# A change to a kernel

A Trainium2 kernel in raw Bass. Each change is traced through the code before it is run; then its result is given, and at the end why.

## The inputs

From the reference program:

~~~python
D_MODEL = 1024
BATCH = 1
SEQ = 256
DEPTH = 1
MEM_LEN = 256
MEM_HEADS = 4
MEM_HEAD_DIM = D_MODEL // MEM_HEADS
A_HEADS = 8
A_HEAD_DIM = 64
A_WIDTH = A_HEADS * A_HEAD_DIM
MOBA_BLOCK = 256
MOBA_TOPK = 3
B_HEADS = 4
B_QK_DIM = 64
B_V_DIM = 2 * B_QK_DIM
B_QK_WIDTH = B_HEADS * 2 * B_QK_DIM
B_WIDTH = B_HEADS * B_V_DIM
MIX_WIDTH = A_WIDTH + B_WIDTH
IN_WIDTH = 3 * A_WIDTH + 2 * B_QK_WIDTH + B_WIDTH
IN_SPLITS = [A_WIDTH, 2 * A_WIDTH, 3 * A_WIDTH, 3 * A_WIDTH + B_QK_WIDTH, 3 * A_WIDTH + 2 * B_QK_WIDTH]
N_ATT_HEADS = A_HEADS + B_HEADS
REL_BUCKETS = 32
REL_MAX_DIST = 128
D_FF = -(-8 * D_MODEL // (3 * 256)) * 256
Q_BLOCK = 128
EPS = 1e-6
NEG_INF = -1e30
DEPTH_2 = 2
N_A = DEPTH_2 // 2
N_B = DEPTH_2 - N_A
N_MEM = 256
HEAD_DIM = 64
RWKV_HEADS = 12
RWKV_DIM = RWKV_HEADS * HEAD_DIM
MEM_DIM = MEM_HEADS * HEAD_DIM
MIX_WIDTH_2 = RWKV_DIM + MEM_DIM
DECAY_LORA = 64
AAA_LORA = 64
MV_LORA = 32
GATE_LORA = 128
A_IN = RWKV_IN + MEM_DIM
MLA_HEADS = 12
def setup_inputs(seed=0):
    out = dict(first_inputs(seed))
    for name, value in second_inputs(seed + 1).items():
        if name != "x":
            out[name + "_2"] = value
    return out
def setup_inputs(seed=0):
    import zlib
    import numpy as np
    out = dict(_drawn_inputs(seed))
    spreads = {}
    factors = {'moba_out_g': 3.377,
     'diff_subln_g': 3.821,
     'cross_norm_g': 8.0,
     'mem_norm_g': 8.0,
     'ffn_norm_g': 3.448,
     'mem_norm_g_2': 8.0,
     'a_norm1_g_2': 2.951,
     'a_aaa_bias_2': 3.092,
     'a_lnx_g_2': 6.161,
     'a_lnx_b_2': 4.619,
     'a_norm2_g_2': 3.496,
     'kv_norm_g_2': 8.0,
     'kv_latent_g_2': 8.0,
     'b_norm1_g_2': 8.0,
     'b_q_norm_g_2': 8.0,
     'b_norm2_g_2': 4.796,
     'final_norm_g_2': 2.857}
    for name, (base, spread) in spreads.items():
        noise = np.random.default_rng([zlib.crc32(name.encode()), seed]).standard_normal(out[name].shape)
        drawn = base * np.exp(spread * noise) if base else spread * noise
        out[name] = __import__('jax').numpy.asarray(drawn.astype(out[name].dtype))
    for name, factor in factors.items():
        out[name] = (out[name] * factor).astype(out[name].dtype)
    return out
~~~

## The kernel

This version passes the check below. Parts that the changes do not touch are left out, as marked.

~~~python
import math
import numpy as np
import concourse.bass as bass
from concourse import mybir
F32 = mybir.dt.float32
F32R = mybir.dt.float32r
I32 = mybir.dt.int32
ACT = mybir.ActivationFunctionType
ALU = mybir.AluOpType
AX = mybir.AxisListType
P = 128
S = 256
# ... lines 13 to 25 left out
A_HEADS, B_HEADS, MEM_HEADS, RW_HEADS, MLA_HEADS = 8, 4, 4, 12, 12
RW = RW_HEADS * 64
RWB = RW // P
C = 64
NC = S // C
LEVELS = 5
SHB = 20
QK = 96
# ... lines 34 to 36 left out
class Signal:
    def __init__(self, nc, name, step=1, **stages):
        self.sem, self.step = nc.alloc_semaphore(name), step
        self.first, self.count, at = {}, stages, 0
        for stage, n in stages.items():
            self.first[stage] = at
            at += n
    def at(self, stage, n):
        assert 0 <= n < self.count[stage], (stage, n)
        return self.sem, self.step * (self.first[stage] + n + 1)
    def all(self, stage):
        return self.at(stage, self.count[stage] - 1)
# ... lines 49 to 51 left out
    def at(self, chain, n):
        return self.chains[chain].at("all", n)
    def all(self, chain):
        return self.chains[chain].all("all")
    def of(self, chain):
        return self.chains[chain].sem
class Steps:
    def __init__(self, nc, engine, name):
        self.engine, self.sem, self.n = engine, nc.alloc_semaphore(name), 0
# ... lines 61 to 64 left out
    def so_far(self):
        return self.sem, self.n
JOBS = {}
# ... lines 68 to 81 left out
AIN_PAIRS = (((18, 19), (20, 21)), ((6, 7), (8, 9)), ((10, 11), (12, 13)), ((0, 1), (2, 3)), ((4, 5),), ((14, 15), (16, 17)))
# ... lines 83 to 101 left out
def schedule():
    units, of = [], {}
    for name, job in JOBS.items():
        of[name] = []
        if len(job) == 2:
            gate_up, down = job
# ... lines 108 to 127 left out
SHIFTED = [b for pairs in AIN_PAIRS for pair in pairs for b in pair if b < SHB]
# ... lines 129 to 148 left out
class Kernel:
# ... lines 150 to 155 left out
    def signals(self):
        nc = self.nc
        att = ATTENTIONS
        heads = {n: a[0] * a[1] for n, a in att.items()}
# ... lines 160 to 215 left out
        self.blocks = Signal(nc, "channel_blocks_made", **{n: (3 if n[:2] == "ff" else 0 if n == "ain4" else 1)
                                                           for n in JOBS if n in RESIDUAL or n in BY_CHANNELS or n[:3] == "ain"})
# ... lines 218 to 220 left out
        self.raw_made = Signal(nc, "raw_channels", ain=11)
# ... lines 222 to 234 left out
        self.exped = Signal(nc, "exps", **heads)
# ... lines 236 to 244 left out
        self.rw_signals()
    def rw_signals(self):
        nc = self.nc
# ... lines 248 to 254 stand in the diff
        self.dve_once = Signal(nc, "dve_made", neg=1, mixcols=1, table=1, lam=3, masks=6, cols=3, scans=6, nrm=2,
                               kkn=6, kn=1, lrk=1, sf=1, r=2, rk=1, rest=2, angle=1, half=1,
                               k_turned=2, q_turned=6)
# ... lines 258 to 263 stand in the diff
        self.xt_p = ChainSignal(nc, "inverse_ts_made", both)
        self.xt_v = ChainSignal(nc, "inverse_ts_added", both)
        self.x_v = ChainSignal(nc, "inverses_turned", both)
        self.kb_p = Signal(nc, "key_rows_turned", chunk=2 * (NC - 1))
        self.kb_a = Signal(nc, "key_rows_kept", chunk=2 * (NC - 1))
        self.rhs_p = ChainSignal(nc, "rhs_made", NC)
        self.rhs_a = ChainSignal(nc, "rhs_kept", NC)
        self.av_p = Signal(nc, "rhs_of_values_made", chunk=2 * (NC - 1))
        self.u_p = ChainSignal(nc, "u_made", NC)
        self.u_a = ChainSignal(nc, "u_kept", NC)
# ... lines 274 to 289 left out
    def work(self, name, kb, shape, dtype=F32):
        size = 4 * int(np.prod(shape[1:]))
        assert kb * KB + size <= self.arena_size, (name, kb * KB + size, self.arena_size)
        return self.nc.alloc_sbuf_tensor_at(name, shape, dtype, offset=int(self.arena + kb * KB))
    def memory(self):
# ... lines 295 to 301 left out
        at = nc.sbuf_base + (-nc.sbuf_base) % 64
# ... lines 303 to 306 left out
        def in_channels(name, kb, shape):
            return nc.alloc_sbuf_tensor_at(name, shape, F32, offset=int(at + kb * KB))
# ... lines 309 to 311 left out
        self.ones, self.mean_col = self.sb("ones", [P, P]), self.sb("mean_column", [P, 2])
        self.ch_ms, self.ch_rstd = self.sb("channel_mean_squares", [P, 8, 4]), self.sb("channel_inverse_rms", [P, 8, 4])
        self.ident, self.minus_half = self.sb("ident", [P, P]), self.sb("minus_half", [P, 16])
# ... lines 315 to 318 left out
        self.masks = self.sb("chunk_masks", [P, 8, C], mybir.dt.bfloat16)
        self.head_of = self.sb("head_of", [P, RWB, RW_HEADS])
        self.same_head, self.centring = self.sb("same_head", [P, P]), self.sb("centring", [P, P])
# ... lines 322 to 329 left out
        work = self.work
# ... lines 331 to 334 left out
        self.bank = [nc.alloc_psum_tensor(f"bank{b}", [P, 512], F32)[:, :] for b in range(8)]
# ... lines 336 to 368 left out
        self.gate_up, self.head_of_t = work("gate_up", 83, [P, RW]), work("head_of_t", 87, [RW_HEADS, RW])
        self.raw = [g[:, 0:2 * S].rearrange("p (k t) -> p k t", k=2) for g in self.gains]
        self.sh, self.qmT = work("shifted", 48, [P, SHB, S]), work("memory_queries", 94, [P, 2, S])
        self.kk, self.lr = work("removal_key", 68, [P, RWB, S]), work("learning_rate", 74, [P, RWB, S])
        self.cs, self.sig = work("cumulated", 8, [P, RWB, NC, C + 1]), work("decay_sigmoid", 14.125, [P, RWB, NC, C + 1])
# ... lines 374 to 380 stand in the diff
        self.vu = work("v_and_u", 84.5, [P, NC, RW])
        self.g_places = [(h, n, work(f"chunk_products_{h}", kb, [P, n, NC, 2 * C])) for h, n, kb in ((0, 6, 68), (6, 3, 14), (9, 3, 48))]
        self.g = [g[:, i, :, :] for _, n, g in self.g_places for i in range(n)]
        self.kb = [work("key_rows_0", 54, [P, RW]), work("key_rows_1", 57, [P, RW]), in_channels("key_rows_2", 12.25, [P, RW])]
        self.xt = work("inverse_t", 8, [P, NT, RW_HEADS, C])
        self.xi = [work(f"inverse_{q}", 20.25 + 1.5 * q, [P, 6, C]) for q in range(2)]
        self.w = [work(f"step_{q}", 1.5 * q, [P, 6, C]) for q in range(2)]
        self.rhs, self.state = work("rhs", 44, [P, 2, RWB, C]), work("state", 80, [P, NC, RWB, C])
# ... lines 389 to 394 left out
        self.causal = work("causal", 0, [P, 384])
# ... lines 396 to 422 left out
    def turned_blocks(self, stage, n):
        m = TURNS[stage][n][2]
        blocks = self.bank[self.turn_bank(stage, n)][:, 0:m * P].rearrange("p (k t) -> p k t", k=m)
# ... lines 426 to 446 left out
    def attention(self, tag):
        n, step, bias = ATTENTIONS[tag]
        spans = (P, S) if bias else (S, S)
        dv = {"b": P, "c": 256}.get(tag, 64)
        return n, step, spans, (0, spans[0]), sum(spans), dv
# ... lines 452 to 478 left out
        at, w = {"a": (0, 64), "b": (512, P), "c": (0, 256), "l": (0, 64)}.get(tag, (RW, 64))
# ... lines 480 to 496 left out
    def latent_heads(self, n):
        which, pair, _ = LATENT_TURNS[n]
        return (self.k96 if which == "k" else self.q96)[:, 2 * pair:2 * pair + 2, :]
    def scale_of(self, tag):
# ... lines 501 to 506 stand in the diff
COL_OF, ROWS_LOADED = {}, 0
for _n, _w in (("a_shift_mu_2", SHB * P), ("a_decay_bias_2", RW), ("a_aaa_bias_2", RW), ("a_k_k_2", RW), ("a_k_a_2", RW),
               ("a_r_k_2", RW), ("a_lnx_g_2", RW), ("a_lnx_b_2", RW)):
    COL_OF[_n] = ROWS_LOADED
    ROWS_LOADED += _w // P
def recurrence_order():
    order = []
    for level in range(1, LEVELS + 1):
        order += [("first", 0, level), ("first", 1, level)]
        order += [("rows", 2 * level - 4, 0)] if 2 <= level < 4 else []
# ... lines 517 to 524 left out
    for level in range(1, LEVELS + 1):
# ... lines 526 to 539 left out
def tensor_program(k):
    nc, PE, bank, ident = k.nc, k.nc.tensor, k.bank, k.ident[:, :]
    def matmul(out, lhs, rhs, start, stop):
        return nc.tensor.matmul(out, lhs, rhs, start=start, stop=stop)
# ... lines 544 to 547 left out
        for sem, value in after:
# ... lines 549 to 566 left out
    def product(name, i, x, turned=None, split=None):
        u, k0, n = k.of[name][i]
        _, _, _, _, _, width, pitch = k.units[u]
        banks, first, final = JOBS[name][4], i == 0, i == len(k.of[name]) - 1
# ... lines 571 to 588 left out
    def first_pass(n, kks, p_, x, start=False, final=False):
        low, w = PASSES[p_]
        for m_ in range(4):
# ... lines 592 to 596 left out
            if final and m_ == 1:
                m.then_inc(k.blocks.sem, 1)
# ... lines 599 to 629 left out
    def channel_product(name, i, x, turned=None, split=None, between=None):
        u, k0, n = k.of[name][i]
        _, _, _, _, _, width, pitch = k.units[u]
        first, final, tiles = i == 0, i == len(k.of[name]) - 1, width // P
# ... lines 634 to 667 left out
    def heads_turned(stage, blocks, banks=(4, 5, 6, 7), freed=()):
# ... lines 669 to 677 left out
    def attention(tag, between=None, after=0):
# ... lines 679 to 925 left out
        for sem, value in freed:
# ... lines 927 to 956 left out
    def way_out(kk, blocks, first=False, final=False):
        i, at = divmod(kk, 4)
# ... lines 959 to 1049 left out
def recurrence_tensor(k, matmul, heads_turned, attention, way_part, projection):
    nc, PE, bank, ident = k.nc, k.nc.tensor, k.bank, k.ident[:, :]
    sh, ar, bk = k.sh, k.ar, k.bk
    def decays_and_rates(m_):
        for b in range(2 * m_, 2 * m_ + 2) if m_ < 3 else ():
            if b == 0:
                PE.wait_ge(k.io_lora, 64)
                PE.wait_ge(*k.r_kept.all("n1"))
                PE.wait_ge(*k.shifted.at("sh", SHIFTED.index(18)))
# ... lines 1059 to 1061 left out
            matmul(bank[4 + b % 2][:, 0:S], k.decay_up[0:64, b * P:(b + 1) * P], sh[0:64, 18, :], True,
                   True).then_inc(k.pe_once.sem, 1)
            matmul(bank[6 + b % 2][:, 0:S], k.aaa_up[64:P, b * P:(b + 1) * P], sh[64:P, 18, :], True,
                   True).then_inc(k.pe_once.sem, 1)
    def squares_and_gates(m_):
        if m_ == 0:
# ... lines 1068 to 1072 left out
            m.then_inc(k.pe_once.sem, 1)
        else:
# ... lines 1075 to 1080 left out
            m.then_inc(k.pe_once.sem, 1)
# ... lines 1082 to 1085 left out
    def norms(m_):
# ... lines 1087 to 1089 left out
        for n in range(3):
# ... lines 1091 to 1094 left out
            m.then_inc(k.pe_once.sem, 1)
    projection(4, 0, norms)
    PE.wait_ge(*k.dve_once.all("kkn"))
    def beside_m0(i):
        if i < 2:
# ... lines 1100 to 1119 stand in the diff
                m = matmul(bank[4 + (h + q) % 4][:, c * P:(c + 1) * P], bk[r0:r0 + 64, h // 2, c, :], ar[r0:r0 + 64, h // 2, c, :], c == 0,
                           c == NC - 1)
# ... lines 1122 to 1127 stand in the diff
            q, m, h0 = n % 2, n // 2, 6 * (n % 2)
            at = LEVELS * m + level - 1
            PE.wait_ge(*k.x_v.at(f"q{q}", at))
            for j in range(6):
                for e in range(2):
                    c, side = 2 * m + e, removal_side(e)
                    mm = matmul(bank[2 * q][side, j * C:(j + 1) * C], k.g[h0 + j][side, c, 0:C], k.xi[q][side, j, :], j == 0, j == 5)
            mm.then_inc(k.w_p.of(f"q{q}"), 1)
        elif piece == "second":
            q, m, h0 = n % 2, n // 2, 6 * (n % 2)
            at = LEVELS * m + level - 1
            PE.wait_ge(*k.w_v.at(f"q{q}", at))
            for j in range(6):
                for e in range(2):
                    side = removal_side(e)
                    mm = matmul(bank[2 * q + 1][side, j * C:(j + 1) * C], k.w[q][side, j, :], k.xt[side, m, h0 + j, :], j == 0, j == 5)
            mm.then_inc(k.xt_p.of(f"q{q}"), 1)
        elif piece == "rows":
            if n == 0:
# ... lines 1147 to 1153 stand in the diff
            for i, b in enumerate(blocks):
                mm = matmul(bank[6 + n % 2][:, i * P:(i + 1) * P], sh[:, 2 * RWB + b, tok * P:(tok + 1) * P], k.centring[:, :],
# ... lines 1156 to 1162 stand in the diff
                mm.then_inc(k.kb_p.sem, 1)
        elif piece in ("values", "rhs"):
            rows = key_side(n)
            if piece == "values" or n == 0:
                if n == 0:
                    PE.wait_ge(*k.kb_a.all("chunk"))
# ... lines 1169 to 1179 left out
            else:
                PE.wait_ge(*k.av_p.at("chunk", 2 * n - 1))
                PE.wait_ge(*k.st_v.at("chunk", n - 1))
# ... lines 1183 to 1201 left out
        elif piece == "state":
            if n:
                PE.wait_ge(*k.st_v.at("chunk", n - 1))
# ... lines 1205 to 1213 left out
        elif piece == "before":
            if n == 0:
                PE.wait_ge(*k.kb_a.all("chunk"))
            elif n == 1:
                PE.wait_ge(*k.ln_a.at("chunk", 0))
# ... lines 1219 to 1221 left out
            if n:
                PE.wait_ge(*k.st_v.at("chunk", n - 1))
                for b in range(RWB):
                    for q in range(2):
                        r0 = 64 * q
# ... lines 1227 to 1232 stand in the diff
                for q in range(2):
                    h, o = 2 * b + q, bank[Y_BANK[n]][64 * q:64 * q + 64, b * C:(b + 1) * C]
                    mm = matmul(o, k.vu[:, n, h * C:(h + 1) * C], k.g[h][:, n, C:2 * C], n == 0 and b == 0, b == RWB - 1)
            mm.then_inc(k.y_p.sem, 1)
        elif piece == "memory":
            PE.wait_ge(*k.ln_a.at("chunk", 1))
            for j in range(2):
                for tok in range(NT):
                    mm = nc.tensor.transpose(bank[7][:, (2 * j + tok) * P:(2 * j + tok + 1) * P], k.xn[:, tok, RW + j * P:RW + (j + 1) * P],
                                             ident)
            mm.then_inc(k.m_p.sem, 1)
        elif piece == "variance":
            PE.wait_ge(*k.sq_a.at("chunk", n))
            if n < 2:
                PE.wait_ge(*k.t_v.at("chunk", n))
            matmul(bank[VARIANCE_BANK[n]][:, 0:RWB * C], k.same_head[:, :], k.ysq[n % 2], True,
                   True).then_inc(k.var_p.sem, 1)
        elif piece == "way":
# ... lines 1251 to 1254 left out
            else:
                way_part("aout0", 0, (1, 2, 3), (2, 3), True)
                PE.wait_ge(*k.ln_a.at("chunk", 3))
                way_part("aout1", 0, range(4), (2, 3), True)
def vector_program(k):
    nc, V, bank = k.nc, k.nc.vector, k.bank
# ... lines 1261 to 1292 left out
    def gained(stage, n, rows):
        tok, k0, m = TURNS[stage][n]
        V.wait_ge(*k.turned.at(stage, n))
        V.tensor_tensor(rows[:, k0:k0 + m, tok * P:(tok + 1) * P],
                        bank[k.turn_bank(stage, n)][:, 0:m * P].rearrange("p (k t) -> p k t", k=m),
                        k.gain_cols(stage)[:, k0:k0 + m].unsqueeze(2).to_broadcast((P, m, P)), ALU.mult).then_inc(k.x_gained.sem, 1)
# ... lines 1299 to 1326 left out
    def heads_kept(name):
        for n in range(2) if name[:2] == "in" else (1,):
            V.wait_ge(*((k.used, k.of[name][-1][0] + 1) if n else k.blocks.at(name, 0)))
            made = k.product_bank(name, n).rearrange("p (k t) -> p k t", k=2)
            if name[:2] == "in":
                V.wait_ge(*k.r_kept.all("mix"))
                heads, R = k.job_heads(name, n), k.R[:, 0:1, :].to_broadcast((P, 2, S))
                if int(name[2]) % 3 == 0:
                    heads, made, R = backwards(heads), by_tile(made), by_tile(R)
# ... lines 1336 to 1345 left out
        V.scalar_tensor_tensor(out=low[:, b, :], in0=k.x[:, b, :], scalar=k.split_gain(stage, part, b), in1=hi[:, b, :].bitcast(F32),
                               op0=ALU.mult, op1=ALU.subtract).then_inc(k.x_lo.sem, 1)
# ... lines 1348 to 1385 left out
    def attention(tag, between=None, finish=None):
# ... lines 1387 to 1504 left out
    V.tensor_reduce(out=k.lamb[:, 0:2], in_=k.lprod[:, :, :], axis=AX.X, op=ALU.add).then_inc(k.dve_once.sem, 1)
# ... lines 1506 to 1574 left out
    def feed_forward(n):
        name, stage = f"ff{n}", f"ffn{n}"
        R = k.R[:, 0:1, :].to_broadcast((P, 2, S))
# ... lines 1578 to 1614 left out
        V.scalar_tensor_tensor(out=k.x[:, b, :], in0=k.x[:, b, :], scalar=k.gain_cols("final", b), in1=k.R[:, 0, :], op0=ALU.mult,
                               op1=ALU.mult).then_inc(k.x1.sem, 1)
# ... lines 1617 to 1630 left out
        k.dve.mark(V.scalar_tensor_tensor(out=red, in0=around, scalar=-part, in1=src, op0=ALU.mult, op1=ALU.add))
# ... lines 1632 to 1660 left out
    def rotate(src, heads, stage, part=0):
# ... lines 1662 to 1675 left out
    queries = k.qr[:, :, :].rearrange("p t (h d) -> p t h d", d=QK)
# ... lines 1677 to 1745 left out
    for half in range(2):
# ... lines 1747 to 1754 left out
def recurrence_vector(k, attention, product, low_part, split):
    nc, V, bank, sh = k.nc, k.nc.vector, k.bank, k.sh
    rB, kB = sh[:, 0:RWB, :], sh[:, RWB:2 * RWB, :]
    kk, lr, cs, ar = k.kk, k.lr, k.cs, k.ar
    R = k.R[:, 1:2, :].to_broadcast((P, 2, S))
    def raw_pair(g, n):
        made = bank[JOBS[f"ain{g}"][4][n]][:, :].rearrange("p (k t) -> p k t", k=2)
        b = AIN_PAIRS[g][n][0]
        V.wait_ge(*made_by(k, g, n))
        if b >= SHB:
            V.tensor_tensor(k.qmT[:, :, :], made, R, ALU.mult).then_inc(k.raw_made.sem, 1)
            return
        at = SHIFTED.index(b)
        if at >= 4:
            V.wait_ge(*k.shifted.at("sh", at - 3))
        V.tensor_tensor(k.raw[at // 2 % 2], made, R, ALU.mult).then_inc(k.raw_made.sem, 1)
    def shift_pair(g, n):
        for b in AIN_PAIRS[g][n]:
            at = SHIFTED.index(b)
            V.wait_ge(*k.raw_made.at("ain", raw_of(g, n)))
            V.wait_ge(*k.kept.at("sh", at))
            V.scalar_tensor_tensor(out=sh[:, b, 1:S], in0=k.raw[at // 2 % 2][:, at % 2, 0:S - 1], scalar=k.col("a_shift_mu_2", b),
                                   in1=sh[:, b, 1:S], op0=ALU.mult, op1=ALU.add).then_inc(k.shifted.sem, 1)
# ... lines 1778 to 1793 left out
    V.wait_ge(*k.pool_once.at("reset", 0))
    for b in range(RWB):
        V.wait_ge(*k.act_once.at("ups", 2 * b))
        V.tensor_tensor_scan(out=cs[:, b, :, :].rearrange("p c t -> p (c t)"), data0=k.reset[:, :, :].rearrange("p c t -> p (c t)"),
                             data1=k.sig[:, b, :, :].rearrange("p c t -> p (c t)"), initial=0.0, op0=ALU.mult,
                             op1=ALU.add).then_inc(k.dve_once.sem, 1)
    product("ain3", 1)
    V.wait_ge(*k.pe_once.at("squares", 0))
    V.tensor_scalar(k.nrm[:, :], bank[7][0:RW_HEADS, 0:S], 1e-24, None, ALU.max).then_inc(k.dve_once.sem, 1)
# ... lines 1803 to 1808 left out
    for b in range(RWB):
        V.wait_ge(*k.pe_once.at("norms", b // 2))
        V.scalar_tensor_tensor(out=kk[:, b, :], in0=kB[:, b, :], scalar=k.col("a_k_k_2", b),
                               in1=bank[4 + b // 2][:, b % 2 * S:(b % 2 + 1) * S], op0=ALU.mult, op1=ALU.mult).then_inc(k.dve_once.sem, 1)
    V.wait_ge(*k.act_once.at("factor", 0))
    V.wait_ge(*k.dve_once.all("kkn"))
    V.tensor_tensor(kB, kB, k.fac[:, :, :], ALU.mult).then_inc(k.dve_once.sem, 1)
# ... lines 1816 to 1821 left out
    def of_chunks(a, half):
        return a[:, 3 * half:3 * half + 3, :].rearrange("p b (m e t) -> p (b m) e t", e=2, t=C)
    def decays(a, half, t0):
        return a[:, 3 * half:3 * half + 3, :, t0:t0 + C].rearrange("p b (m e) t -> p (b m) e t", e=2)
    def removals(half):
        return ar[:, 3 * half:3 * half + 3, :, 0:C].rearrange("p b (m e) t -> p (b m) e t", e=2)
    def queries(half):
        return ar[:, 3 * half:3 * half + 3, :, C:2 * C].rearrange("p b (m e) t -> p (b m) e t", e=2)
# ... lines 1830 to 1834 left out
    def products(half):
# ... lines 1836 to 1838 left out
        k.dve.mark(V.scalar_tensor_tensor(out=removals(half), in0=of_chunks(kk, half), scalar=-1.0, in1=decays(k.down, half, 0),
                                          op0=ALU.mult, op1=ALU.mult))
        k.dve.mark(V.tensor_tensor(additions(half), of_chunks(lr, half), decays(k.up, half, 1), ALU.mult))
        for e in range(2):
            k.dve.mark(V.tensor_tensor(keys(half, e), of_chunks(kB, half)[:, :, e, :], decays(k.up, half, 1)[:, :, e, :], ALU.mult))
    def beside_m0(i):
        if i == 0:
            products(0)
        if i == 1:
# ... lines 1848 to 1861 stand in the diff
                if b < RWB - 1:
                    k.dve.mark(r)
            r.then_inc(k.dve_once.sem, 1)
    attention("m0", beside_m0)
    split["end"] = k.total_units
    def side_columns(n):
# ... lines 1868 to 1876 stand in the diff
        for e in range(2):
            side, c = removal_side(e), 2 * m + e
            for first, n_, g in k.g_places:
                if h0 <= first < h0 + 6:
                    k.dve.mark(V.tensor_tensor(k.xt[side, m, first:first + n_, :], g[side, :, c, 0:C],
                                               k.masks[side, 2:3, :].to_broadcast((C, n_, C)), ALU.mult))
        V.wait_ge(*k.dve.so_far())
        V.tensor_tensor(k.xt[:, m, h0:h0 + 6, :], k.xt[:, m, h0:h0 + 6, :], k.unit[:, :].unsqueeze(1).to_broadcast((P, 6, C)),
# ... lines 1885 to 1889 left out
    V.wait_ge(*k.dve_once.all("r"))
    for half in range(2):
        for h in range(6 * half, 6 * half + 6):
            masked(h)
# ... lines 1894 to 1901 stand in the diff
            first_inverse(n)
        elif piece == "first":
            q, at = n % 2, LEVELS * (n // 2) + level - 1
# ... lines 1905 to 1910 stand in the diff
            xt = k.xt[:, m, h0:h0 + 6, :]
            V.tensor_tensor(xt, bank[2 * q + 1][:, 0:6 * C].rearrange("p (h t) -> p h t", h=6), xt, ALU.add).then_inc(k.xt_v.of(f"q{q}"), 1)
            if level < LEVELS:
                V.wait_ge(*k.xt_v.at(f"q{q}", at))
# ... lines 1915 to 1918 left out
        elif piece == "rest" and n == 0:
            V.wait_ge(*k.act_once.all("rk"))
            V.tensor_tensor(rest[:, :, :], rest[:, :, :], sh[:, 2 * RWB:3 * RWB, :], ALU.mult).then_inc(k.dve_once.sem, 1)
        elif piece == "rest":
            V.wait_ge(*k.act_once.all("gate"))
            V.wait_ge(*k.dve_once.at("rest", 0))
# ... lines 1925 to 1930 left out
        elif piece == "state":
            V.wait_ge(*k.st_p.at("chunk", n))
            V.tensor_tensor(k.state[:, n + 1, :, :], bank[6][:, 0:RWB * C].rearrange("p (b v) -> p b v", b=RWB),
                            k.state_factor[:, :, n:n + 1].to_broadcast((P, RWB, C)), ALU.mult).then_inc(k.st_v.sem, 1)
# ... lines 1935 to 1942 left out
        elif piece == "y":
            V.wait_ge(*k.sq_a.at("chunk", n))
# ... lines 1945 to 1947 left out
        elif piece == "scale":
            V.wait_ge(*k.rs_a.at("chunk", n))
            V.wait_ge(*k.t_v.at("chunk", n))
            V.wait_ge(*k.dve_once.all("rest"))
            tokens = slice(n * C, (n + 1) * C)
            for part, b0, b1 in out_parts(n):
                ys, rs = (x[:, b0 * C:b1 * C] for x in (k.ys[n], k.ysq[n % 2]))
                k.dve.mark(V.tensor_tensor(ys, ys, rs, ALU.mult))
                V.wait_ge(*k.dve.so_far())
                ys = ys.rearrange("p (b t) -> p b t", t=C)
                V.tensor_tensor(ys, ys, rest[:, b0:b1, tokens], ALU.add).then_inc(k.o_v.sem, 1)
        elif piece == "lows":
            tokens = slice(n * C, (n + 1) * C)
            for part, b0, b1 in out_parts(n):
                V.wait_ge(*k.o_hi.at("chunk", part))
# ... lines 1963 to 1965 left out
    V, made = k.nc.vector, k.bank[5][made_side(n, 1), 0:RWB * C].rearrange("p (b v) -> p b v", b=RWB)
# ... lines 1967 to 1974 left out
def scalar_program(k):
    nc, A, bank = k.nc, k.nc.scalar, k.bank
    split = {"n": 0, "end": k.of["aout0"][0][0]}
    def hi(n):
        while split["n"] < min(n, split["end"]):
# ... lines 1980 to 1984 left out
            A.activation(k.w_hi[:, s, :], k.w_raw[:, s, :], ACT.Copy).then_inc(k.hi_done, 1)
# ... lines 1986 to 2062 left out
    def attention(tag, between=None, finish=None):
        n, step, spans, off, total, dv = k.attention(tag)
        bias = ATTENTIONS[tag][2]
        def exponentials(heads):
            for h in heads:
                L = k.lbuf[:, h % 2, 0:total] if bias else bank[4 + h % 2][:, 0:total]
                E, stat = k.exps(tag, h), k.stats[:, h % 4, :]
                A.wait_ge(*k.maxed.at(tag, h))
                if step == 1 and h >= 2:
                    A.wait_ge(*k.e_turned.at(tag, h - 2))
                if step == 2 and h // 2 >= 2:
                    A.wait_ge(*k.e_turned.at(tag, h // 2 - 2))
                for tok in range(NT):
                    e = A.activation(E[:, off[tok]:off[tok] + spans[tok]], L[:, off[tok]:off[tok] + spans[tok]], ACT.Exp,
                                     bias=stat[:, tok:tok + 1],
                                     scale=-1.0 if bias else k.rstd_cols("cross")[:, tok:tok + 1] if tag == "c" else k.scale_of(tag),
                                     accum_out=stat[:, 2 + tok:3 + tok])
                    if tok == 0:
                        k.act.mark(e)
                e.then_inc(k.exped.sem, 1)
        for i in range(n + 2 + (finish is not None)):
            exponentials(k.in_turn(tag, i)[0])
            if 1 <= i <= n:
                A.wait_ge(*k.e_turned.at(tag, i - 1))
                if i >= 3:
                    A.wait_ge(*k.pv.at(tag, i - 3))
                at = ((i - 1) % 2) * 512
                made, kept = bank[6 + (i - 1) % 2][:, 0:total], k.ptbuf[:, at:at + total]
                if tag == "b":
                    made, kept = made.rearrange("p (c t) -> p c t", t=P)[:, :, ::-1], kept.rearrange("p (c t) -> p c t", t=P)
                A.activation(kept, made, ACT.Copy).then_inc(k.pt.sem, 1)
            exponentials(k.in_turn(tag, i)[1])
            if 2 <= i < n + 2 and step == 2:
                A.wait_ge(*k.pv.at(tag, i - 2))
                A.activation(k.head_out(tag, i - 2), bank[2 + i % 2][:, 0:NT * dv].rearrange("p (t d) -> p t d", t=NT),
                             ACT.Copy).then_inc(k.o.sem, 1)
            if finish is not None and i >= 3:
                finish(i - 3)
            if between is not None and i < n + 2:
                between(i)
# ... lines 2103 to 2142 left out
        for tile, (at, n) in enumerate(((P, P), (0, S))):
# ... lines 2144 to 2285 left out
    def latent_attention():
        _, _, spans, off, total, _ = k.attention("l")
        for i in range(MLA_HEADS + 3):
            if i < MLA_HEADS:
# ... lines 2290 to 2298 left out
                e.then_inc(k.exped.sem, 1)
            if i == 0:
                channels_hi("bmix", (0, 1))
            if 2 <= i < MLA_HEADS + 2:
# ... lines 2303 to 2307 left out
                A.activation(k.ptbuf[:, at:at + total], bank[6 + j % 2][:, 0:total], ACT.Copy).then_inc(k.pt.sem, 1)
            if (i >= 4 and i % 2 == 0) or i == MLA_HEADS + 2:
                n = i // 2 - 2
                A.wait_ge(*k.pair_made.at("l", n))
                A.activation(k.OC["bmix"][0][:, n, :], bank[2 + n % 2][:, 0:S], ACT.Copy).then_inc(k.pair_hi.sem, 1)
# ... lines 2313 to 2318 left out
    for b in range(KT):
# ... lines 2320 to 2322 left out
        A.activation(k.xg[:, b, :], k.x[:, b, :], ACT.Copy, scale=k.gain_cols("last", b)).then_inc(k.last_gained.sem, 1)
    A.wait_ge(*k.rstd_done.all("last"))
    for half in range(2):
        A.wait_ge(*k.last_turned.at("last", half))
        A.activation(k.xn[:, 1, 512 * half:512 * half + 512], bank[2 + half][:, :], ACT.Copy,
                     scale=k.rstd_cols("last")[:, 1:2]).then_inc(k.last_rows_a.sem, 1)
def recurrence_scalar(k, attention, product, hi, split):
    A, bank, sh = k.nc.scalar, k.bank, k.sh
    def keep_pair(g, n):
        A.wait_ge(*k.raw_made.at("ain", raw_of(g, n)))
        for b in AIN_PAIRS[g][n]:
            at = SHIFTED.index(b)
            A.activation(sh[:, b, :], k.raw[at // 2 % 2][:, at % 2, :], ACT.Copy, scale=k.omm[:, b:b + 1]).then_inc(k.kept.sem, 1)
    A.wait_ge(*k.pool_once.all("less"))
    keep_pair(0, 0)
    A.wait_ge(*k.shifted.at("sh", SHIFTED.index(18)))
    A.activation(sh[0:64, 18, :], sh[0:64, 18, :], ACT.Tanh).then_inc(k.act_once.sem, 1)
    A.wait_ge(*k.shifted.at("sh", SHIFTED.index(19)))
    A.activation(sh[:, 19, :], sh[:, 19, :], ACT.Sigmoid).then_inc(k.act_once.sem, 1)
# ... lines 2342 to 2345 left out
    A.wait_ge(*k.pool_once.at("sig0", 0))
    for b in range(RWB):
        A.wait_ge(*k.pe_once.at("up", 2 * b))
        A.activation(k.sig[:, b, :, 1:C + 1], bank[4 + b % 2][:, 0:S].rearrange("p (c t) -> p c t", c=NC), ACT.Sigmoid,
                     bias=k.col("a_decay_bias_2", b)).then_inc(k.act_once.sem, 1)
        A.wait_ge(*k.pe_once.at("up", 2 * b + 1))
# ... lines 2352 to 2355 left out
    A.wait_ge(*k.shifted.at("sh", SHIFTED.index(11)))
# ... lines 2357 to 2370 left out
    for n in range(3):
        A.wait_ge(*k.pe_once.at("gate", n))
        A.activation(k.gate[:, n, :, :], bank[4 + n][:, :].rearrange("p (k t) -> p k t", k=2), ACT.Copy).then_inc(k.act_once.sem, 1)
    keep_pair(3, 0)
    keep_pair(3, 1)
    A.wait_ge(*k.dve_once.all("scans"))
    A.activation(k.down[:, :, :, :], k.cs[:, :, :, :], ACT.Exp, scale=-KAPPA, bias=k.middle[:, 0:1]).then_inc(k.act_once.sem, 1)
    A.wait_ge(*k.act_once.at("e1", 0))
    A.activation(k.up[:, :, :, :], k.cs[:, :, :, :], ACT.Exp, scale=KAPPA, bias=k.middle[:, 1:2]).then_inc(k.act_once.sem, 1)
    product("ain4", 0)
# ... lines 2381 to 2394 stand in the diff
        a = A.activation(k.gated[:, b, :], k.gate[:, b // 2, b % 2, :], ACT.Copy, scale=k.col("a_lnx_g_2", b))
        if b < RWB - 1:
            k.act.mark(a)
    a.then_inc(k.act_once.sem, 1)
    for piece, n, level in recurrence_order():
        if piece == "rows":
            m, j = n // 2, n % 2
            A.wait_ge(*k.ht_turned.at("v", n))
            for e in range(2):
                rows, width = key_side(e), P * (4, 2)[j]
                A.activation(k.vu[rows, 2 * m + e, 512 * j:512 * j + width], bank[6 + j][rows, 0:width], ACT.Copy).then_inc(k.act_once.sem, 1)
        elif piece == "keys":
            for j, blocks in enumerate((4, 2)):
                A.wait_ge(*k.kb_p.at("chunk", 2 * n + j))
                A.activation(k.kb[n][:, 512 * j:512 * j + P * blocks], bank[4 + j][:, 0:P * blocks], ACT.Copy).then_inc(k.kb_a.sem, 1)
        elif piece == "rhs":
            side = removal_side(n)
            for q in range(2 if n < 2 else 1):
                A.wait_ge(*k.rhs_p.at(f"q{q}", n))
                A.activation(k.rhs[side, q, :, :], bank[4 + q][made_side(n, q), 0:RWB * C].rearrange("p (b v) -> p b v", b=RWB),
                             ACT.Copy).then_inc(k.rhs_a.of(f"q{q}"), 1)
        elif piece == "u":
            for q in range(2 if n < 2 else 1):
                A.wait_ge(*k.u_p.at(f"q{q}", n))
                A.activation(solutions(k, n, q), bank[4 + q][made_side(n, q), 0:RWB * C].rearrange("p (b v) -> p b v", b=RWB),
                             ACT.Copy).then_inc(k.u_a.of(f"q{q}"), 1)
        elif piece == "high":
            hi(k.of["aout0"][0][0] + n + 1)
        elif piece == "y":
            A.wait_ge(*k.y_p.at("chunk", n))
            if n >= 2:
                A.wait_ge(*k.o_v.at("chunk", n - 2))
            A.activation(k.ysq[n % 2], bank[Y_BANK[n]][:, 0:RWB * C], ACT.Square, scale=0.125).then_inc(k.sq_a.sem, 1)
        elif piece == "memory":
            A.wait_ge(*k.m_p.all("one"))
            A.activation(k.OC["amix"][0][:, RWB:KT, :], bank[7][:, :].rearrange("p (k t) -> p k t", k=2), ACT.Copy).then_inc(k.m_hi.sem, 1)
        elif piece == "variance":
            A.wait_ge(*k.var_p.at("chunk", n))
            A.activation(k.ysq[n % 2], bank[VARIANCE_BANK[n]][:, 0:RWB * C], ACT.Ln, bias=k.lnx_eps[:, 0:1]).then_inc(k.ln_a.sem, 1)
        elif piece == "scale":
            rs = k.ysq[n % 2]
            A.wait_ge(*k.ln_a.at("chunk", n))
# ... lines 2437 to 2439 left out
def scaled_hi(k, n):
    A = k.nc.scalar
    for part, b0, b1 in out_parts(n):
        A.wait_ge(*k.o_v.at("chunk", part))
        A.activation(k.OC["amix"][0][:, b0:b1, n * C:(n + 1) * C], k.ys[n][:, b0 * C:b1 * C].rearrange("p (b t) -> p b t", t=C),
                     ACT.Copy).then_inc(k.o_hi.sem, 1)
def gpsimd_program(k):
    nc, G, t = k.nc, k.nc.gpsimd, k.t
    def load_gain(name):
        nc.gpsimd.dma_start(k.gain_of(name), t[GAINS[name][1]].to_broadcast((P, GAINS[name][2]))).then_inc(k.io_gain[GAINS[name][0] % 2], 16)
    def power(stage, n, ms, eps, factor=None):
# ... lines 2451 to 2455 left out
        G.wait_ge(*k.pool.so_far())
# ... lines 2457 to 2466 left out
    def channel_norm(stage):
# ... lines 2468 to 2473 left out
        G.wait_ge(*k.pool.so_far())
# ... lines 2475 to 2478 left out
    def channel_norm_twice():
# ... lines 2480 to 2482 left out
        for out, in0, in1, op in ((0, 0, None, ALU.pow), (2, 0, 0, ALU.mult)):
            G.wait_ge(*k.pool.so_far())
            k.pool.mark(G.tensor_tensor(rstd[:, out:out + 2], rstd[:, in0:in0 + 2],
                                        k.minus_half[:, 0:2] if in1 is None else rstd[:, in1:in1 + 2], op))
        G.wait_ge(*k.pool.so_far())
        k.pool.mark(G.tensor_tensor(rstd[:, 2:4], rstd[:, 2:4], ms[:, 2:4], ALU.mult))
        G.wait_ge(*k.pool.so_far())
        k.pool.mark(G.tensor_scalar(rstd[:, 2:4], rstd[:, 2:4], EPS, None, ALU.add))
        G.wait_ge(*k.pool.so_far())
        k.pool.mark(G.tensor_tensor(rstd[:, 2:4], rstd[:, 2:4], k.minus_half[:, 0:2], ALU.pow))
        G.wait_ge(*k.pool.so_far())
# ... lines 2494 to 2499 left out
    G.wait_ge(*k.pool.so_far())
    G.affine_select(out=k.ident[:, :], in_=k.ident[:, :], compare_op=ALU.not_equal, fill=1.0, base=0, pattern=[[-1, P]],
                    channel_multiplier=1).then_inc(k.pool_once.sem, 1)
    G.memset(k.minus_half[:, :], -0.5).then_inc(k.pool_once.sem, 1)
    G.wait_ge(*k.pool_once.at("half", 0))
    G.memset(k.ones[:, :], 1.0).then_inc(k.pool_once.sem, 1)
    G.memset(k.mean_col[:, :], 1.0 / D).then_inc(k.pool_once.sem, 1)
# ... lines 2507 to 2510 left out
    for side in (slice(0, C), slice(C, P)):
        G.wait_ge(*k.pool.so_far())
        k.pool.mark(G.memset(k.same_head[side, side], 1.0))
        k.pool.mark(G.tensor_copy(k.unit[side, :], k.ident[side, side]))
    G.wait_ge(*k.pool.so_far())
    k.pool.mark(G.tensor_scalar(k.centring[:, :], k.same_head[:, :], -1.0 / C, None, ALU.mult))
    G.wait_ge(*k.pool.so_far())
    G.tensor_tensor(k.centring[:, :], k.centring[:, :], k.ident[:, :], ALU.add).then_inc(k.pool_once.sem, 1)
# ... lines 2519 to 2525 left out
    nc.gpsimd.dma_start(k.freq[:, :], t["inv_freq"].to_broadcast((P, 16))).then_inc(k.io_const, 16)
# ... lines 2527 to 2538 left out
    G.tensor_scalar(k.omm[:, :], k.cols[:, COL_OF["a_shift_mu_2"]:COL_OF["a_shift_mu_2"] + SHB], -1.0, 1.0, ALU.mult,
                    ALU.add).then_inc(k.pool_once.sem, 1)
    G.tensor_scalar(k.omk[:, :], k.cols[:, COL_OF["a_k_a_2"]:COL_OF["a_k_a_2"] + RWB], -1.0, 1.0, ALU.mult,
                    ALU.add).then_inc(k.pool_once.sem, 1)
# ... lines 2543 to 2556 left out
        nc.gpsimd.dma_start(dst, t[name]).then_inc(k.io_lora, 16)
    channel_norm_twice()
    G.memset(k.sig[:, :, :, 0:1], 0.0).then_inc(k.pool_once.sem, 1)
# ... lines 2560 to 2565 stand in the diff
    channel_norm("ffn1")
    channel_norm("kvb")
    k.pool.mark(G.memset(k.causal[:, :], 0.0))
    for c0, w, base in ((0, P, 0), (P, S, P)):
        G.wait_ge(*k.pool.so_far())
        z = G.affine_select(out=k.causal[:, c0:c0 + w], in_=k.causal[:, c0:c0 + w], compare_op=ALU.is_ge, fill=NEG, base=base,
                            pattern=[[-1, w]], channel_multiplier=1)
        if c0 == 0:
            k.pool.mark(z)
    z.then_inc(k.pool_once.sem, 1)
# ... lines 2576 to 2578 left out
    for tok in range(NT):
        G.tensor_copy(k.kcat[:, tok, :].rearrange("p (h d) -> p h d", d=QK)[:, :, 64:96],
                      k.ckr[:, tok, 256:288].unsqueeze(1).to_broadcast((P, MLA_HEADS, 32))).then_inc(k.pool_once.sem, 1)
    channel_norm("ffn2")
    channel_norm("last")
def sync_program(k):
# ... lines 2585 to 2592 left out
    for half in range(2):
        cols = slice(512 * half, 512 * half + 512)
        for tok, rows in enumerate((k.last_rows_v, k.last_rows_a)):
            SP.wait_ge(*rows.at("last", half))
# ... lines 2597 to 2623 left out
def triangle_masks():
    r, c = np.arange(P)[:, None], np.arange(P)[None, :]
    masks = [r < c, r <= c, r < c, r <= c, r > c]
    for level in range(7):
# ... lines 2628 to 2630 left out
    return np.stack(masks, axis=1).astype(np.float32)
def constants():
    half = 16
# ... lines 2634 to 2681 left out
~~~

## The check

Each version is built for the chip and then run in the instruction-level simulator with its race detector on. The run must end, and the outputs must be finite and agree with the reference within bounds. A version can fail by a data race, a semaphore race, a deadlock, NaN or inf, wrong values, a read of memory that it has not written, or a refusal by the build. The simulator fills memory that was never written with NaN and refuses most reads of bytes that still belong to an earlier tile.

## Change 1, to the kernel above

~~~diff
--- before.py
+++ after.py
@@ -248,7 +248,7 @@
         self.bias_made = nc.alloc_semaphore("bias_lines_made")
         self.line_kept = nc.alloc_semaphore("bias_lines_kept")
         self.pe_once = Signal(nc, "pe_products", mixcols=1, cols=1, up=12, squares=1, gate=3, norms=3, rk=3)
-        self.pool_once = Signal(nc, "pool_made", ident=1, half=1, ones=2, blocks=1, less=2, sig0=1, reset=1, causal=1, k_rot=2)
+        self.pool_once = Signal(nc, "pool_made", ident=1, half=1, ones=2, blocks=1, less=2, sig0=1, reset=1, cut=6, causal=1, k_rot=2)
         self.act_once = Signal(nc, "act_made", table=2, lam=1, tanh=2, ups=12, squares=1, factor=1, sqrt=1, gate=3, e1=1, e2=1, rk=3,
                                gated=1, v=8, sin=1, abs=1, cos=1, kcat=2)
         self.kept, self.shifted = Signal(nc, "tokens_kept", sh=SHB), Signal(nc, "tokens_shifted", sh=SHB)
@@ -258,6 +258,7 @@
         both = 2 * LEVELS
         self.g_p = Signal(nc, "chunk_products", heads=RW_HEADS)
         self.g_v = Signal(nc, "chunk_products_masked", heads=RW_HEADS)
+        self.g_a = Signal(nc, "query_products_kept", heads=RW_HEADS)
         self.xt0 = Signal(nc, "inverse_t_first", batch=4)
         self.w_p = ChainSignal(nc, "steps_made", both)
         self.w_v = ChainSignal(nc, "steps_masked", both)
@@ -374,7 +375,7 @@
         self.down, self.up = work("decay_down", 14.125, [P, RWB, NC, C + 1]), work("decay_up_exp", 8, [P, RWB, NC, C + 1])
         self.sqk, self.nrm = work("removal_key_squares", 24, [P, RWB, S]), work("inverse_norms", 21.5, [RW_HEADS, S])
         self.reset = work("chunk_starts", 20.25, [P, NC, C + 1])
-        self.fac, self.rk = work("key_factor", 30, [P, RWB, S]), in_channels("r_k", 6.125, [P, RWB, S])
+        self.fac, self.rk = work("key_factor", 30, [P, RWB, S]), work("r_k", 68, [P, RWB, S])
         self.ar, self.bk = work("a_and_r", 24, [P, RWB, NC, 2 * C]), work("b_and_k", 36, [P, RWB, NC, 2 * C])
         self.gate = self.xn[:, :, 0:RW].rearrange("p t (j s) -> p j t s", s=S)
         self.gated, self.rest = in_channels("gate_and_gain", 6.125, [P, RWB, S]), in_channels("y_rest", 0, [P, RWB, S])
@@ -501,6 +502,7 @@
         return {"c": 0.0625, "l": float(QK) ** -0.5}.get(tag, 0.125)
     def col(self, name, b):
         return self.cols[:, COL_OF[name] + b:COL_OF[name] + b + 1]
+RK_BANK = (0, 4, 5)
 Y_BANK, VARIANCE_BANK = (7, 7, 7, 6), (7, 7, 2, 3)
 ROW_NORMS = ("mix", "mem", "moba", "mem2", "lat", "qlat")
 CH_NORMS = ("cross", "ffn0", "n1", "ffn1", "kvb", "ffn2", "last")
@@ -1100,20 +1102,21 @@
             projection(5, i)
         if i == 1:
             PE.wait_ge(*k.raw_made.at("ain", 7))
+        if i == 4:
+            PE.wait_ge(*k.dve_once.at("rk", 0))
+            PE.wait_ge(*k.exped.all("m0"))
+            for n in range(3):
+                matmul(bank[RK_BANK[n]][:, :].rearrange("p (k t) -> p k t", k=2), k.same_head[:, :], k.rk[:, 2 * n:2 * n + 2, :], True,
+                       True).then_inc(k.pe_once.sem, 1)
     attention("m0", beside_m0)
     PE.wait_ge(*k.exped.all("m0"))
     PE.wait_ge(*k.pt.all("m0"))
+    PE.wait_ge(*k.dve_once.all("r"))
     for h in range(0, RW_HEADS, 2):
-        if h in (0, 6):
-            PE.wait_ge(*k.dve_once.at("r", h // 6))
-        if h == 10:
-            PE.wait_ge(*k.dve_once.at("rk", 0))
-            PE.wait_ge(*k.raw_made.all("ain"))
-            for n in range(3):
-                matmul(bank[n][:, :].rearrange("p (k t) -> p k t", k=2), k.same_head[:, :], k.rk[:, 2 * n:2 * n + 2, :], True,
-                       True).then_inc(k.pe_once.sem, 1)
+        if h == 4:
+            PE.wait_ge(*k.act_once.at("rk", 1))
         if h >= 4:
-            PE.wait_ge(*k.g_v.at("heads", h - 3))
+            PE.wait_ge(*k.g_a.at("heads", h - 3))
         for c in range(NC):
             for q in range(2):
                 r0 = 64 * q
@@ -1122,6 +1125,7 @@
                 if c == NC - 1:
                     m.then_inc(k.g_p.sem, 1)
     PE.wait_ge(*k.act_once.all("rk"))
+    PE.wait_ge(*k.raw_made.all("ain"))
     PE.wait_ge(*k.o.all("m0"))
     for piece, n, level in recurrence_order():
         if piece == "first":
@@ -1147,7 +1151,7 @@
                 PE.wait_ge(*k.shifted.all("sh"))
                 PE.wait_ge(*k.pool_once.at("blocks", 0))
             if n < 2:
-                PE.wait_ge(*k.g_v.all("heads"))
+                PE.wait_ge(*k.g_a.all("heads"))
             else:
                 PE.wait_ge(*k.act_once.at("v", 2 * n - 3))
             tok, blocks = n // 2, ((0, 1, 2, 3), (4, 5))[n % 2]
@@ -1156,7 +1160,7 @@
                             i == 0, i == len(blocks) - 1)
             mm.then_inc(k.ht_turned.sem, 1)
         elif piece == "keys":
-            PE.wait_ge(*(k.kb_a.at("chunk", 2 * n - 1) if n else k.g_v.all("heads")))
+            PE.wait_ge(*(k.kb_a.at("chunk", 2 * n - 1) if n else k.g_a.all("heads")))
             for j, blocks in enumerate(((0, 1, 2, 3), (4, 5))):
                 for i, b in enumerate(blocks):
                     mm = nc.tensor.transpose(bank[4 + j][:, i * P:(i + 1) * P], bk[:, b, n, :], ident)
@@ -1227,6 +1231,8 @@
                         matmul(bank[Y_BANK[n]][r0:r0 + 64, b * C:(b + 1) * C], k.state[r0:r0 + 64, n, b, :], ar[r0:r0 + 64, b, n, C:2 * C],
                                b == 0, False)
         elif piece == "y":
+            if n == 0:
+                PE.wait_ge(*k.pool_once.all("cut"))
             for q in range(2):
                 PE.wait_ge(*k.u_a.at(f"q{q}", n))
             for b in range(RWB):
@@ -1848,14 +1854,10 @@
             products(1)
             V.tensor_tensor(k.state_factor[:, :, :], k.down[:, :, 0:NC - 1, C:C + 1].rearrange("p b c o -> p b (c o)"),
                             k.up[:, :, 1:NC, 0:1].rearrange("p b c o -> p b (c o)"), ALU.mult).then_inc(k.dve_once.sem, 1)
-        if i in (2, 3):
-            if i == 2:
-                V.wait_ge(*k.shifted.at("sh", SHIFTED.index(5)))
-                V.wait_ge(*k.dve.so_far())
-            V.tensor_tensor(queries(i - 2), of_chunks(rB, i - 2), decays(k.down, i - 2, 1), ALU.mult).then_inc(k.dve_once.sem, 1)
-        if i == 4:
-            raw_pair(5, 0)
-            raw_pair(5, 1)
+            V.wait_ge(*k.shifted.at("sh", SHIFTED.index(5)))
+            V.wait_ge(*k.dve.so_far())
+            for half in range(2):
+                V.tensor_tensor(queries(half), of_chunks(rB, half), decays(k.down, half, 1), ALU.mult).then_inc(k.dve_once.sem, 1)
             for b in range(RWB):
                 r = V.scalar_tensor_tensor(out=k.rk[:, b, :], in0=rB[:, b, :], scalar=k.col("a_r_k_2", b), in1=kB[:, b, :], op0=ALU.mult,
                                            op1=ALU.mult)
@@ -1868,9 +1870,10 @@
         return k.masks[:, n:n + 1, :].to_broadcast((P, 6, C))
     def masked(h):
         V.wait_ge(*k.g_p.at("heads", h))
-        V.tensor_tensor(k.g[h][:, :, :], bank[4 + h % 4][:, :].rearrange("p (c z) -> p c z", c=NC),
-                        k.masks[:, 0:2, :].rearrange("p a t -> p (a t)").unsqueeze(1).to_broadcast((P, NC, 2 * C)),
-                        ALU.mult).then_inc(k.g_v.sem, 1)
+        if h == 0:
+            V.wait_ge(*k.pe_once.all("rk"))
+        V.tensor_tensor(k.g[h][:, :, 0:C], bank[4 + h % 4][:, :].rearrange("p (c z) -> p c z", c=NC)[:, :, 0:C],
+                        k.masks[:, 0:1, :].to_broadcast((P, NC, C)), ALU.mult).then_inc(k.g_v.sem, 1)
     def first_inverse(n):
         m, h0 = n // 2, 6 * (n % 2)
         V.wait_ge(*k.g_v.at("heads", h0 + 5))
@@ -1894,8 +1897,9 @@
         first_inverse(half)
         V.wait_ge(*k.xt0.at("batch", half))
         turn(half)
-    shift_pair(5, 0)
-    shift_pair(5, 1)
+        if half == 0:
+            raw_pair(5, 0)
+            raw_pair(5, 1)
     rest = k.rest
     for piece, n, level in recurrence_order():
         if piece == "batch":
@@ -1905,6 +1909,9 @@
             V.wait_ge(*k.w_p.at(f"q{q}", at))
             V.tensor_tensor(k.w[q][:, :, :], bank[2 * q][:, 0:6 * C].rearrange("p (h t) -> p h t", h=6), side_columns(2 + level),
                             ALU.mult).then_inc(k.w_v.of(f"q{q}"), 1)
+            if (n, level) == (1, 1):
+                shift_pair(5, 0)
+                shift_pair(5, 1)
         elif piece == "second":
             q, m, h0, at = n % 2, n // 2, 6 * (n % 2), LEVELS * (n // 2) + level - 1
             V.wait_ge(*k.xt_p.at(f"q{q}", at))
@@ -2381,14 +2388,21 @@
     keep_pair(4, 0)
     product("ain5", 0)
     product("ain5", 1)
-    def beside_m0(i):
-        if i >= 4:
-            keep_pair(5, i - 4)
-    attention("m0", beside_m0)
+    def query_products(heads):
+        for h in heads:
+            A.wait_ge(*k.g_v.at("heads", h))
+            A.activation(k.g[h][:, :, C:2 * C], bank[4 + h % 4][:, :].rearrange("p (c z) -> p c z", c=NC)[:, :, C:2 * C],
+                         ACT.Copy).then_inc(k.g_a.sem, 1)
+    attention("m0")
     split["end"] = k.total_units
     for n in range(3):
         A.wait_ge(*k.pe_once.at("rk", n))
-        A.activation(k.rest[:, 2 * n:2 * n + 2, :], bank[n][:, :].rearrange("p (t s) -> p t s", t=2), ACT.Copy).then_inc(k.act_once.sem, 1)
+        A.activation(k.rest[:, 2 * n:2 * n + 2, :], bank[RK_BANK[n]][:, :].rearrange("p (t s) -> p t s", t=2),
+                     ACT.Copy).then_inc(k.act_once.sem, 1)
+    query_products(range(6))
+    keep_pair(5, 0)
+    keep_pair(5, 1)
+    query_products(range(6, RW_HEADS))
     A.wait_ge(*k.dve_once.all("r"))
     A.wait_ge(*k.act_once.all("gate"))
     for b in range(RWB):
@@ -2560,6 +2574,11 @@
     k.pool.mark(G.memset(k.reset[:, :, :], 1.0))
     G.wait_ge(*k.pool.so_far())
     G.memset(k.reset[:, :, 0:1], 0.0).then_inc(k.pool_once.sem, 1)
+    for first, n, g in k.g_places:
+        G.wait_ge(*k.g_a.at("heads", first + n - 1))
+        for side in (slice(0, C), slice(C, P)):
+            G.affine_select(out=g[side, :, :, C:2 * C], in_=g[side, :, :, C:2 * C], compare_op=ALU.is_ge, fill=0.0, base=0,
+                            pattern=[[0, n], [0, NC], [1, C]], channel_multiplier=-1).then_inc(k.pool_once.sem, 1)
     G.wait_ge(*k.o_v.all("chunk"))
     load_gain("lat")
     load_gain("q")
~~~

### Trace

1. The diff, hunk by hunk.
- `pool_once` gains `cut=6`, between `reset` and `causal`.
- New signal `g_a` with 12 counts.
- `rk` moves from `in_channels` 6.125 to `work` 68 KB.
- `RK_BANK = (0, 4, 5)` is new.
- PE: the three rk products move to `i == 4` of m0, into banks 0, 4, 5. The "r" wait goes before the head loop. There is a new wait at `h == 4`, and reuse from h = 4 follows `g_a`. The `raw_made.all` wait moves after the loop.
- PE "rows" and "keys" wait on `g_a`. PE "y" with n = 0 waits on `cut`.
- Vector: the queries and rk move into `i == 1`. `masked` writes columns 0:C only. `raw_pair(5, *)` moves after half 0, and `shift_pair(5, *)` after "first" (1, 1).
- Scalar: rest is copied from `RK_BANK`, `query_products` is new, and `keep_pair(5, *)` moves.
- GpSimd: six `affine_select` over columns C:2C of `g`.

2. Counters. `cut`: `g_places` has 3 entries, two sides each, so 6 increments on `pool_once`. They are issued after the reset memset and before `causal`, which matches the declared stage order. `g_a`: `range(6)` plus `range(6, 12)` gives 12. `g_v` still gets one per `masked(h)`, 12. `dve_once`: `r=2`, then `rk=1`, in that order at i = 1. The counts agree.

3. Does `rk` at 68 KB destroy something live? It takes 6·256·4 = 6144 bytes, 68 to 74 KB, exactly the range of `kk`. `products(0)` and `products(1)` read `kk` and mark their instructions; `V.wait_ge(*k.dve.so_far())` then precedes the rk writes. The printed readers of `kk` are finished by then. `g[0]` to `g[2]` also start at 68 KB. `masked(0)` now has `V.wait_ge(*k.pe_once.all("rk"))`, so PE has finished reading `rk` before `g[0]` is written. The SBUF side is covered on the printed lines.

4. Are the inputs of the moved vector work ready at i = 1? The queries read `rB`, blocks 0 to 5. The last of these is block 5, index 15 in `SHIFTED`, and that wait is kept. `g[6]` at 14 KB lies over `down`, and `g[9]` at 48 KB lies over `rB`. Both are written by the same engine much later, after `V.wait_ge(*k.dve_once.all("r"))` and the rk products have signalled. Nothing is found here.

5. Deadlock at PE i = 4? PE waits for `dve_once.at("rk", 0)`, issued at vector i = 1, and for `exped.all("m0")`, four exponentials. The score heads needed for these must precede the turn of head 3. The scalar waits for `e_turned(h - 2)`, at most head 1 when step is 1. No cycle shows. `masked(0)` waits on rk products that PE issues before any head product, so that does not close a cycle either.

6. Is bank 4 or 5 free when the rk products write it? Scores live in `bank[4 + h % 2]`, read by the exponentials; `exped.all("m0")` covers that read. The write goes: n = 0 to bank 0, n = 1 to bank 4, n = 2 to bank 5, each 512 columns, the whole bank.

7. How long must banks 4 and 5 keep those values? The reader is scalar: `A.wait_ge(*k.pe_once.at("rk", n))`, then an activation from `bank[RK_BANK[n]]` into `rest`. It stands after `attention("m0")`. Each copy raises `act_once` "rk".

The next PE writes of these banks are in the head loop, `bank[4 + (h + q) % 4]`:
- h = 0: q = 0 writes bank 4, q = 1 writes bank 5.
- h = 2: banks 6 and 7.
- h = 4: banks 4 and 5 again.
- h = 10: banks 6 and 7.

8. What orders the h = 0 writes after the scalar copies? Waits before h = 0 are `exped.all("m0")`, `pt.all("m0")` and `dve_once.all("r")`. The last `exped` and the last `pt` are raised inside the scalar's attention, before the rest copies. "r" is raised by vector at i = 1. None implies `act_once` "rk". The new wait is under `if h == 4:`, and `if h >= 4:` guards `g_a`. So trips h = 0 and h = 2 issue with no wait on the copies.

Scalar issues the rest copies n = 0, 1, 2 after its attention. PE, after the same `pt` value, has the last value products and then the head products. The c = 0 product of h = 0 has start set and overwrites bank 4 columns 0 to 127, which hold the rk sum that `rest[:, 2:4]` needs. Bank 5 has the same fault for `rest[:, 4:6]`.

9. Could some other edge rescue it? The last of the values kept by vector (`o`) is waited for only after the loop. `masked(0)` waits for `g_p` and `pe_once` rk, neither from scalar. The `pe_once` wait on scalar orders the copy after the rk product, but not before the later overwrite. At h = 4 `act_once.at("rk", 1)` comes two trips too late, and `g_a.at("heads", 1)` would already imply it, since the scalar copies come first in its queue. The pair stays unordered. The Trainium skill's PSUM page also says that TensorE writing and ScalarE reading one bank and quadrant at once is a collision error, with no stall to protect it.

10. Bank 0: the old rk products waited for `raw_made.all("ain")`; now `raw_pair(5, 0)` comes after `masked` of half 0, which itself needs the rk products. If ain5 holds bank 0, its result would be lost. The bank list of `JOBS` is left out, so this is not decided.

11. The new GpSimd cut: `g` is in SBUF, the waits are `g_a` 5, 8 and 11, and partition minus column with `is_ge` keeps column ≥ row within each half. This matches `r <= c`. Readers of columns C:2C in "y" wait for `cut`. "first" and the inverse read only 0:C, so they are disjoint. `raw_pair(5)` before `keep_pair(5)`: scalar serves heads 0 to 5 first, vector masks 0 to 5 first, so neither blocks the other.

12. Weighing. The unordered pair of step 8 exists on every schedule: PE writes banks 4 and 5 at h = 0 while the scalar copies to `rest` may be pending or running. Wrong values in `rest` would be its consequence, but the race detector should meet the conflict first. The bank 0 question would point the same way. Forecast: a data race on PSUM bank 4 (then 5) between the first chunk products and the rest copy.

Verdict before the run: it fails with a data race (chance of passing: 5 in 100).

### Result

The version failed with a data race.

~~~text
PsumBankConflict: PSUM bank conflict (core 0): Activation READ(bank4) and the earlier PE WRITE(bank4) both use PSUM bank 4, partitions 0-31, and nothing orders them: the earlier instruction is PE instruction #3923 and engine Activation is only synchronized with PE instructions through #3913.
Prior Instruction I-4489 :  PE Matmult out=[dt.float32@bank4_set+256:[[512, 128], [1, 128]]] in=[dt.float32@a_and_r_129_set+256:[[3072, 64], [1, 128]], dt.float32@b_and_k_130_set+256:[[3072, 64], [1, 128]]] start_tensor_calc=False stop_tensor_calc=False tile_size=(64, 128) tile_position=(0, 0) 
Current Instruction I-12623 : ACT Activation wait:S[pe_products]>=23 out=[dt.float32@y_rest_132_set+512:[[1536, 128], [1, 512]]] in=[dt.float32@bank4_set:[[512, 128], [1, 512]], 0, 1, 0] func=ActivationFunctionType.Copy  update:S[act_made]++1
~~~

## Trying a fix

Step 8 found it: the bank4 Matmult is h = 0's chunk product, and the Activation, waiting for pe_products 23, is rest copy n = 1. All copies must precede h = 0. Step 10's open bank 0 question likely hides another overwrite; free bank 6 removes it.

~~~diff
--- before.py
+++ after.py
@@ -503,5 +503,5 @@
     def col(self, name, b):
         return self.cols[:, COL_OF[name] + b:COL_OF[name] + b + 1]
-RK_BANK = (0, 4, 5)
+RK_BANK = (6, 4, 5)
 Y_BANK, VARIANCE_BANK = (7, 7, 7, 6), (7, 7, 2, 3)
 ROW_NORMS = ("mix", "mem", "moba", "mem2", "lat", "qlat")
@@ -1106,4 +1106,5 @@
             PE.wait_ge(*k.dve_once.at("rk", 0))
             PE.wait_ge(*k.exped.all("m0"))
+            PE.wait_ge(*k.pt.at("m0", 2))
             for n in range(3):
                 matmul(bank[RK_BANK[n]][:, :].rearrange("p (k t) -> p k t", k=2), k.same_head[:, :], k.rk[:, 2 * n:2 * n + 2, :], True,
@@ -1113,7 +1114,6 @@
     PE.wait_ge(*k.pt.all("m0"))
     PE.wait_ge(*k.dve_once.all("r"))
+    PE.wait_ge(*k.act_once.all("rk"))
     for h in range(0, RW_HEADS, 2):
-        if h == 4:
-            PE.wait_ge(*k.act_once.at("rk", 1))
         if h >= 4:
             PE.wait_ge(*k.g_a.at("heads", h - 3))
~~~

All three rest copies now precede the first chunk product, so banks 4, 5 and 6 keep their sums. Turned head 2 leaves bank 6 at pt 2, and head 3 uses bank 7. Scalar reaches the copies without needing a chunk product, so no cycle appears. No counts or space change. The left-out attention lines and the new GpSimd cut, which the stopped run may not have reached, are the remaining risks. Chance of passing: 80 in 100.

The patched version passed the check.

The pass confirms the wait before h = 0 and was not followed by a run on a chip. It cures the fault. The overlap that it takes away was almost wholly the fault itself: only the first bank 4 product could rightly have run beside copy n = 2, because the bank 5 product behind it in PE's queue needs that copy done. The same wait after the loop is now redundant. "Step 10's open bank 0 question likely hides another overwrite" guessed at left-out lines. No printed run shows that overwrite; the reported fault needed neither bank 6 nor its `pt` wait.

## Why change 1 failed

Two engines that use one PSUM bank and quadrant must be ordered, and the last reader must finish before the next writer starts; the rule is in both the message and the Trainium skill's PSUM page. Before the change the sums lay in banks 0 to 2, away from the loop's banks 4 to 7, so the wait after the loop was enough. A chip could give wrong values, since nothing keeps the write from destroying the sums before the copy or colliding with the read (not run).

The trace in hindsight. The forecast of the trace was right, and step 8 decided it; the message names the c = 2 product of the trip where the step named c = 0, and both belong to the same unordered run. Step 11 is false in "partition minus column with `is_ge`": `[1, C]` with `channel_multiplier=-1` gives column minus partition; its conclusion, column ≥ row, stands. Step 4 is false in "Both are written by the same engine": VectorE now writes only columns 0:C of `g[6]` and `g[9]`, while ScalarE writes C:2C in `query_products` and GpSimd cuts them; the order still holds, because ScalarE waits for `g_v` of that head and GpSimd for `g_a`. Step 5 leaned on left-out attention lines for the order of scores and turns, and step 10 on the left-out bank list. The patched version keeps the products at `i == 4` and the cut, so its pass shows that these neither hang nor conflict in the simulator. It moves the first product from bank 0 to bank 6, so it does not answer step 10. The bank 5 conflict is likely, not reported.

To carry over. When a product is moved to another PSUM bank, find the next writer of that bank and check that its wait for the reader's completion stands before its first write to that bank, not only before a later reuse.
